# A change to a kernel

A Trainium2 kernel in Tile. Each change is traced through the code before it is run; then its result is given, and at the end why.

## The inputs

From the reference program:

~~~python
D_MODEL = 2048
BATCH = 1
SEQ = 256
DEPTH = 1
CHUNK = 64
HG_HEADS = 8
HG_DK = 128
HG_DV = 128
HG_WIDTH = HG_HEADS * HG_DV
AT_HEADS = 16
AT_DH = 64
AT_WIDTH = AT_HEADS * AT_DH
LEFT_CHUNKS = 8
BAND = (LEFT_CHUNKS + 1) * CHUNK
REL_CLIP = 256
N_REL = 2 * REL_CLIP + 1
D_FF = 4 * D_MODEL
N_BRANCH = 2
EPS = 1e-6
D_IN = 4 * HG_WIDTH + 3 * AT_WIDTH + N_BRANCH * D_MODEL
SPLIT_POINTS = (HG_WIDTH, 2 * HG_WIDTH, 3 * HG_WIDTH, 4 * HG_WIDTH,
                4 * HG_WIDTH + AT_WIDTH, 4 * HG_WIDTH + 2 * AT_WIDTH, 4 * HG_WIDTH + 3 * AT_WIDTH)
kernel_name = "hybrid_hgrn2_chunkattn_gated_block"
_drawn_inputs = setup_inputs
def setup_inputs(seed: int = 0) -> dict:
    key = jax.random.key(seed)
    ks = jax.random.split(key, 13)
    f32 = jnp.float32
    x = jax.random.normal(ks[0], (BATCH, SEQ, D_MODEL), f32)
    w_in = jax.random.normal(ks[1], (DEPTH, D_MODEL, D_IN), f32) * D_MODEL ** -0.5
    lb_logits = jax.random.normal(ks[2], (DEPTH + 1, HG_WIDTH), f32)
    hg_norm_w = 1.0 + 0.02 * jax.random.normal(ks[3], (DEPTH, HG_DV), f32)
    rel_bias = 0.1 * jax.random.normal(ks[4], (DEPTH, AT_HEADS, N_REL), f32)
    w_branch_a = jax.random.normal(ks[5], (DEPTH, HG_WIDTH, D_MODEL), f32) * HG_WIDTH ** -0.5
    w_branch_b = jax.random.normal(ks[6], (DEPTH, AT_WIDTH, D_MODEL), f32) * AT_WIDTH ** -0.5
    w_out = jax.random.normal(ks[7], (DEPTH, D_MODEL, D_MODEL), f32) * D_MODEL ** -0.5
    norm_mix_w = 1.0 + 0.02 * jax.random.normal(ks[8], (DEPTH, D_MODEL), f32)
    norm_mlp_w = 1.0 + 0.02 * jax.random.normal(ks[9], (DEPTH, D_MODEL), f32)
    w_up = jax.random.normal(ks[10], (DEPTH, D_MODEL, D_FF), f32) * D_MODEL ** -0.5
    w_down = jax.random.normal(ks[11], (DEPTH, D_FF, D_MODEL), f32) * D_FF ** -0.5
    norm_final_w = 1.0 + 0.02 * jax.random.normal(ks[12], (D_MODEL,), f32)
    return {"x": x, "w_in": w_in, "lb_logits": lb_logits, "hg_norm_w": hg_norm_w,
            "rel_bias": rel_bias, "w_branch_a": w_branch_a, "w_branch_b": w_branch_b,
            "w_out": w_out, "norm_mix_w": norm_mix_w, "norm_mlp_w": norm_mlp_w,
            "w_up": w_up, "w_down": w_down, "norm_final_w": norm_final_w}
def setup_inputs(seed=0):
    import zlib
    import numpy as np
    out = dict(_drawn_inputs(seed))
    spreads = {}
    factors = {'hg_norm_w': 21.624,
     'rel_bias': 44.645,
     'norm_mix_w': 5.431,
     'norm_mlp_w': 14.59,
     'norm_final_w': 24.835}
    for name, (base, spread) in spreads.items():
        noise = np.random.default_rng([zlib.crc32(name.encode()), seed]).standard_normal(out[name].shape)
        drawn = base * np.exp(spread * noise) if base else spread * noise
        out[name] = __import__('jax').numpy.asarray(drawn.astype(out[name].dtype))
    for name, factor in factors.items():
        out[name] = (out[name] * factor).astype(out[name].dtype)
    return out
~~~

## The kernel

This version passes the check below.

~~~python
from contextlib import ExitStack
import concourse.bass as bass
import concourse.tile as tile
from concourse import mybir
from concourse._compat import with_exitstack
from concourse.masks import make_identity
F32 = mybir.dt.float32
F32R = mybir.dt.float32r
I32 = mybir.dt.int32
AF = mybir.ActivationFunctionType
ALU = mybir.AluOpType
AX = mybir.AxisListType
PSUM = bass.MemoryType.PSUM
P = 128
T = 256
NM = T // P
D = 2048
KD = D // P
FF = 8192
NC = 512
CH = 64
EPS = 1e-6
HG = 1024
DK = 128
NH = 4
NEG = -1e30
LN_MIN = 2.0 ** -64
C_HQ, C_HF, C_AQ, C_AK, C_GA, C_GB = 0, HG, 2 * HG, 3 * HG, 4 * HG, 4 * HG + D
C_HI, C_HG, C_AV = 0, HG, 2 * HG
def bc(ap, pos, n):
    dims = [list(d) for d in ap.ap]
    dims.insert(pos, [0, n])
    return bass.AP(tensor=ap.tensor, offset=ap.offset, ap=dims)
def rev(ap):
    (p, n), (step, size) = ap.ap
    return bass.AP(tensor=ap.tensor, offset=ap.offset + (size - 1) * step, ap=[[p, n], [-step, size]])
@with_exitstack
def tile_hybrid_block(
    ctx: ExitStack,
    tc: tile.TileContext,
    x, x_t, cols, w_in_t, w_in_n, hg_norm_w, rel_bias, w_branch_a, w_branch_b,
    w_out, w_up, w_down, norm_final_w, out,
):
    nc = tc.nc
    x, out = x[0], out[0]
    rel_bias = rel_bias[0]
    const = ctx.enter_context(tc.tile_pool(name="const", bufs=1))
    apool = ctx.enter_context(tc.tile_pool(name="apool", bufs=8))
    small = ctx.enter_context(tc.tile_pool(name="small", bufs=4))
    wpool_cm = tc.tile_pool(name="wpool", bufs=1)
    wpool = wpool_cm.__enter__()
    ps_cms = [tc.tile_pool(name=n, bufs=2, space=PSUM) for n in ("ps_acc", "ps_tp", "ps_sm")]
    ps_acc, ps_tp, ps_sm = [cm.__enter__() for cm in ps_cms]
    vt = const.tile([P, 48], F32, name="vt")
    nc.scalar.dma_start(vt, cols)
    wmix, wmlp = vt[:, 0:16], vt[:, 16:32]
    ident = const.tile([P, P], F32, name="ident")
    make_identity(nc, ident)
    ones = const.tile([P, 1], F32, name="ones")
    nc.gpsimd.memset(ones, 1.0)
    warm = const.tile([P, P], F32, name="warm")
    ps_warm = ps_sm.tile([P, P], F32, name="ps_warm", tag="sm")
    with tc.high_priority(offset=10000):
        nc.vector.memset(warm, 0.0)
        for _ in range(12):
            nc.tensor.matmul(ps_warm, warm, warm, start=True, stop=True)
    mhalf = const.tile([P, 32], F32, name="mhalf")
    nc.gpsimd.memset(mhalf[:, 0:4], -0.5)
    room = small.tile([P, 8], F32, name="room", tag="room", bufs=1)
    nc.gpsimd.memset(room, 0.0)
    def split(hi, lo, src, copy=None):
        (copy or nc.scalar.copy)(hi, src)
        nc.vector.tensor_tensor(lo, src, hi.bitcast(F32), op=ALU.subtract)
    def rsqrt(dst, ssq, n, width):
        ms = small.tile([P, width], F32, name="ms", tag=f"ms{width}")
        nc.vector.tensor_scalar(ms, ssq, 1.0 / n, EPS, op0=ALU.mult, op1=ALU.add)
        nc.gpsimd.tensor_tensor(dst, ms, mhalf[:, :width], op=ALU.pow)
    def new_act(what):
        return apool.tile([P, 4, 2, T], F32R, name=f"act_{what}", tag="act")
    def transpose4(src, what):
        tp = ps_tp.tile([P, 4, P], F32, name=f"tp_{what}", tag="tp")
        for j in range(4):
            nc.tensor.transpose(tp[:, j, :], src[:, j * P:(j + 1) * P], ident)
        return tp
    def weights(w, n0, nkt, ncols, what, pieces=None, kt0=0, beside=0):
        kpr = 4 * NC // ncols
        half = kpr // 2
        pieces = list(pieces or ())
        for k0 in range(0, nkt, kpr):
            raw = wpool.tile([P, 4 * NC], F32, name=f"raw_{what}_{k0}", tag="raw", bufs=3)
            narrow = w.shape[-1] < ncols
            if narrow:
                nb, k8 = ncols // T, (kt0 + k0) % 8
                nc.sync.dma_start(raw.rearrange("p (c a n) -> p c a n", c=nb, n=T),
                                  w[n0 // T:n0 // T + nb, (kt0 + k0) // 8, :, k8:k8 + kpr, :].rearrange("c p a n -> p c a n"))
                raw = raw.rearrange("p (c a n) -> p a c n", c=nb, n=T)
            else:
                raw = raw.rearrange("p (a n) -> p a n", n=ncols)
            def load(a, n):
                (nc.scalar if k0 + a < beside else nc.sync).dma_start(raw[:, a:a + n, :], w[n0 // ncols, (kt0 + k0) // kpr, :, a:a + n, :])
            if not pieces and not narrow:
                load(0, kpr)
            for i in range(0, kpr, half):
                wh = wpool.tile([P, 2 * NC], F32R, name=f"wh_{what}_{k0 + i}", tag="wh", bufs=4)
                wl = wpool.tile([P, 2 * NC], F32R, name=f"wl_{what}_{k0 + i}", tag="wl", bufs=4)
                wh = wh.rearrange("p (a n) -> p a n", n=ncols)
                wl = wl.rearrange("p (a n) -> p a n", n=ncols)
                a = 0
                while a < half:
                    n = pieces.pop(0) if pieces else half
                    if n < half:
                        load(i + a, n)
                    with tc.high_priority(offset=2000):
                        dst = [w_[:, a:a + n].rearrange("p a (c n) -> p a c n", n=T) if narrow else w_[:, a:a + n]
                               for w_ in (wh, wl)]
                        split(*dst, raw[:, i + a:i + a + n], nc.vector.tensor_copy if n == 1 and not beside else None)
                    for j in range(a, a + n):
                        yield k0 + i + j, wh[:, j, :], wl[:, j, :]
                    a += n
    def new_acc(what):
        return ps_acc.tile([P, 2, NC], F32, name=f"acc_{what}", tag="acc")
    def gemm(lhs, w, n0, nkt, what, tail=0, kt0=0):
        acc = [new_acc(f"{what}_{m}")[:, 0, :] for m in range(NM)] if tail else new_acc(what)
        part = (lambda m: acc[m]) if tail else (lambda m: acc[:, m, :])
        def mm(m, kt, wh, wl):
            h = lhs[kt // 4][:, kt % 4, 0, m * P:(m + 1) * P]
            lo = lhs[kt // 4][:, kt % 4, 1, m * P:(m + 1) * P]
            nc.tensor.matmul(part(m), h, wh, start=kt == 0, stop=False)
            nc.tensor.matmul(part(m), h, wl, start=False, stop=False)
            nc.tensor.matmul(part(m), lo, wh, start=False, stop=kt == nkt - 1)
        held = []
        for kt, wh, wl in weights(w, n0, nkt, NC, what, kt0=kt0):
            if kt >= nkt - tail:
                held.append((kt, wh, wl))
                continue
            for m in range(NM):
                mm(m, kt, wh, wl)
        for m in range(NM):
            for a in held:
                mm(m, *a)
        return acc
    def gemm_t(rhs, w, n0, nkt, what):
        acc = new_acc(what)
        for a in weights(w, n0, nkt, T, what):
            mm_t(acc, rhs, nkt, *a)
        return acc
    def mm_t(acc, rhs, nkt, kt, wh, wl):
        r = rhs[kt // 4][:, kt % 4]
        for cb in range(2):
            c = slice(cb * P, (cb + 1) * P)
            if kt:
                nc.tensor.matmul(acc[:, cb, 0:T], wl[:, c], r[:, 0, :], start=False, stop=False)
            nc.tensor.matmul(acc[:, cb, :], wh[:, c], r.rearrange("p u t -> p (u t)"),
                             start=kt == 0, stop=kt == nkt - 1)
            if kt == 0:
                nc.tensor.matmul(acc[:, cb, 0:T], wl[:, c], r[:, 0, :], start=False, stop=False)
    def add_parts(dst, acc):
        with tc.high_priority(offset=2000):
            nc.scalar.copy(dst, acc[:, :, T:])
            nc.vector.tensor_tensor(dst, acc[:, :, 0:T], dst, op=ALU.add)
    hpool_cm = tc.tile_pool(name="hpool", bufs=1, reuse_waits="tile")
    hp = hpool_cm.__enter__()
    def h2(what, bufs=10):
        return hp.tile([P, 2, T], F32, name=what, tag="h2", bufs=bufs)
    xT = [new_act(f"x{c}") for c in range(4)]
    accs = [new_acc("hf0"), new_acc("hq0")]
    ws = [weights(w_in_t, C_HF, KD, T, "hf0", (1, 1) + (2,) * 7),
          weights(w_in_t, C_HQ, KD, T, "hq0", (1, 1) + (2,) * 7, beside=4)]
    steps = [1, 1] + [2] * (KD // 2 - 1)
    starts = [sum(steps[:i]) for i in range(len(steps))]
    xsq = small.tile([P, NM], F32, name="xsq", tag="xsq", bufs=1)
    def squares(m):
        xr = apool.tile([P, D], F32, name=f"xr{m}", tag="act")
        nc.sync.dma_start(xr, x[m * P:(m + 1) * P, :])
        nc.scalar.activation(xr, xr, AF.Square, accum_out=xsq[:, m:m + 1])
    done = [0, 0]
    for kt, n in zip(starts, steps):
        c, a = kt // 4, kt % 4
        xw = h2(f"xw{kt}")[:, :n]
        nc.sync.dma_start(xw, x_t[:, kt:kt + n, :])
        with tc.high_priority(offset=2000):
            for j in range(n):
                g, hi = wmix[:, kt + j:kt + j + 1], xT[c][:, a + j, 0, :]
                if kt < 2:
                    nc.vector.tensor_scalar(hi, xw[:, j, :], g, None, op0=ALU.mult)
                else:
                    nc.scalar.activation(hi, xw[:, j, :], AF.Copy, scale=g)
                nc.vector.scalar_tensor_tensor(xT[c][:, a + j, 1, :], xw[:, j, :], g, hi.bitcast(F32),
                                               op0=ALU.mult, op1=ALU.subtract)
        for i in range(2):
            while done[i] < kt + n:
                mm_t(accs[i], xT, KD, *next(ws[i]))
                done[i] += 1
    def rows(factors, what):
        wide = small.tile([P, NM, P], F32, name=f"wide_{what}", tag="wide", bufs=2)
        nc.vector.tensor_copy(wide, bc(factors, 2, P))
        tp = ps_tp.tile([P, NM, P], F32, name=f"tp_{what}", tag="tp")
        for m in range(NM):
            nc.tensor.transpose(tp[:, m, :], wide[:, m, :], ident)
        r = const.tile([P, T], F32, name=f"rows_{what}")
        nc.vector.tensor_copy(r, tp.rearrange("p m t -> p (m t)"))
        return r
    l0, l1 = vt[:, 32:40], vt[:, 40:48]
    lb = const.tile([P, 8], F32, name="lb")
    omlb = const.tile([P, 8], F32, name="omlb")
    lm = const.tile([P, 8], F32, name="lm")
    e01 = const.tile([P, 2, 8], F32, name="e01")
    nc.vector.tensor_tensor(lm, l0, l1, op=ALU.max)
    nc.vector.tensor_tensor(e01[:, 0, :], l0, lm, op=ALU.subtract)
    nc.vector.tensor_tensor(e01[:, 1, :], l1, lm, op=ALU.subtract)
    nc.scalar.activation(e01, e01, AF.Exp)
    nc.vector.tensor_tensor(lm, e01[:, 0, :], e01[:, 1, :], op=ALU.add)
    nc.vector.reciprocal(lm, lm)
    nc.vector.tensor_tensor(lb, e01[:, 0, :], lm, op=ALU.mult)
    nc.vector.tensor_scalar(omlb, lb, -1.0, 1.0, op0=ALU.mult, op1=ALU.add)
    def band(v, pattern, top):
        nc.gpsimd.memset(v, 1.0)
        nc.gpsimd.affine_select(v, v, pattern=pattern, compare_op=ALU.is_ge,
                                fill=0.0, base=0, channel_multiplier=1)
        nc.gpsimd.affine_select(v, v, pattern=[[-k, n] for k, n in pattern], compare_op=ALU.is_ge,
                                fill=0.0, base=top - 1, channel_multiplier=-1)
    LEVELS = (2, 8, 32)
    mask1 = const.tile([P, 64], F32, name="mask1")
    band(mask1, [[-2, 64]], 1)
    masks = const.tile([P, len(LEVELS), 192], F32, name="masks")
    for i, B in enumerate(LEVELS):
        v = masks[:, i, :].rearrange("p (n k b) -> p n k b", k=6, b=B)
        for k0, k1 in ((0, 3), (3, 5), (5, 6)):
            band(v[:, :, k0:k1, :], [[-4 * B, 32 // B], [-B, k1 - k0], [0, B]], B)
    reset = const.tile([P, 2 * T], F32, name="reset")
    nc.gpsimd.memset(reset, 1.0)
    nc.gpsimd.memset(reset.rearrange("p (c t) -> p c t", t=CH)[:, :, 0:1], 0.0)
    hgw = const.tile([P, DK], F32, name="hgw")
    nc.gpsimd.dma_start(hgw, bass.AP(tensor=hg_norm_w.tensor, offset=hg_norm_w.offset, ap=[[0, P], [1, DK]]))
    c128 = const.tile([P, 2, 4], F32, name="c128")
    nc.gpsimd.memset(c128, 1.0)
    f0, z0 = h2("f0"), h2("zq0")
    add_parts(f0, accs[0])
    add_parts(z0, accs[1])
    acc_f1 = gemm_t(xT, w_in_t, C_HF + T, KD, "hf1")
    for m in range(NM):
        squares(m)
    rstd = const.tile([P, NM], F32, name="rstd")
    rsqrt(rstd, xsq, D, NM)
    rstd_t = rows(rstd, "rstd")
    rstd8_t = const.tile([P, T], F32, name="rstd8_t")
    nc.vector.tensor_scalar(rstd8_t, rstd_t, 0.125, None, op0=ALU.mult)
    f1, z1 = h2("f1"), h2("zq1")
    add_parts(f1, acc_f1)
    add_parts(z1, gemm_t(xT, w_in_t, C_HQ + T, KD, "hq1"))
    def z_t(col, what, dst, factor, acc=None):
        add_parts(dst, acc or gemm_t(xT, w_in_t, col, KD, what))
        nc.vector.tensor_tensor(dst, dst, bc(factor, 1, 2), op=ALU.mult)
        return dst
    def hf_pair(u, f):
        nc.vector.tensor_tensor(f, f, bc(rstd_t, 1, 2), op=ALU.mult)
        nc.scalar.activation(f, f, AF.Sigmoid)
        for h in range(2):
            hh = 2 * u + h
            nc.vector.tensor_scalar(f[:, h, :], f[:, h, :], omlb[:, hh:hh + 1], lb[:, hh:hh + 1],
                                    op0=ALU.mult, op1=ALU.add)
        kk = h2(f"kk{u}")
        nc.vector.tensor_scalar(kk, f, -1.0, 1.0, op0=ALU.mult, op1=ALU.add)
        nc.vector.tensor_scalar(f, f, LN_MIN, None, op0=ALU.max)
        lg = h2(f"lg{u}")
        nc.scalar.activation(lg, f, AF.Ln)
        b = h2(f"b{u}")
        nc.vector.tensor_tensor_scan(b.rearrange("p h t -> p (h t)"), reset,
                                     lg.rearrange("p h t -> p (h t)"), 0.0, ALU.mult, ALU.add)
        return f, kk, b
    def hq_pair(u, z, g):
        nc.vector.tensor_tensor(z, z, bc(rstd_t, 1, 2), op=ALU.mult)
        s = h2(f"sq{u}")
        nc.scalar.activation(s, z, AF.Sigmoid)
        q = hp.tile([P, 2, NM, 192], F32, name=f"q{u}", tag="q", bufs=2)
        half = lambda a: a.rearrange("p h (m t) -> p h m t", t=P)
        nc.vector.scalar_tensor_tensor(q[:, :, :, 0:P], half(z), DK ** -0.5, half(s), op0=ALU.mult, op1=ALU.mult)
        odd = lambda a: a.rearrange("p h m (j u) -> p h m j u", u=2)[:, :, :, :, 1]
        for h in range(2):
            nc.vector.tensor_tensor(q[:, h, :, P:], odd(q[:, :, :, 0:P])[:, h], odd(half(g))[:, h], op=ALU.mult)
        return q
    def v_chunk(g):
        acc = gemm(xT, w_in_n, C_HI + g * NC, KD, f"hi{g}")
        vs = []
        for m in range(NM):
            v = hp.tile([P, NC], F32, name=f"v{g}{m}", tag="tok", bufs=5)
            nc.scalar.activation(v, acc[:, m, :], AF.Copy, scale=rstd[:, m:m + 1])
            vs.append(v)
        return vs
    def hg_chunk(g):
        acc = gemm(xT, w_in_n, C_HG + g * NC, KD, f"hg{g}")
        gws = []
        for m in range(NM):
            s = hp.tile([P, NC], F32, name=f"gw{g}{m}", tag="tok", bufs=5)
            nc.scalar.activation(s, acc[:, m, :], AF.Sigmoid, scale=rstd[:, m:m + 1])
            nc.vector.scalar_tensor_tensor(s, acc[:, m, :], rstd[:, m:m + 1], s, op0=ALU.mult, op1=ALU.mult)
            s3 = s.rearrange("p (h d) -> p h d", d=DK)
            nc.vector.tensor_tensor(s3, s3, bc(hgw, 1, NH), op=ALU.mult)
            gws.append(s)
        return gws
    def hgrn_scores(n, kk, b, q):
        sd = hp.tile([P, 2, NM, P], F32, name=f"sd{n}", tag="sd", bufs=2)
        for h in range(2):
            ps = ps_sm.tile([P, NM, 192], F32, name=f"ps{n}_1{h}", tag="sm")
            for m in range(NM):
                nc.tensor.matmul(ps[:, m, :], kk[:, h, m * P:(m + 1) * P], q[:, h, m, :], start=True, stop=True)
            nc.vector.tensor_tensor(sd[:, h], ps[:, :, 0:P], bc(ident, 1, NM), op=ALU.mult)
            nc.vector.copy_predicated(sd[:, h].rearrange("p m (j u) -> p m j u", u=2)[:, :, :, 1],
                                      bc(mask1.bitcast(I32), 1, NM), ps[:, :, P:])
        for i, B in enumerate(LEVELS):
            npar = 2 * T // (4 * B)
            blocks = lambda a: a.rearrange("p h t -> p (h t)").rearrange("p (n v b) -> p n v b", v=4, b=B)
            bv = blocks(b)
            end = bv[:, :, :, B - 1]
            el = hp.tile([P, npar, 4, B], F32, name=f"el{n}_{B}", tag="e", bufs=2)
            nc.vector.tensor_tensor(el, bc(end, 3, B), bv, op=ALU.subtract)
            nc.scalar.activation(el, el, AF.Exp)
            kl = hp.tile([P, npar, 4, B], F32, name=f"kl{n}_{B}", tag="kl", bufs=3)
            nc.vector.tensor_tensor(kl, blocks(kk), el, op=ALU.mult)
            er = hp.tile([P, npar, 4, B], F32, name=f"er{n}_{B}", tag="e", bufs=2)
            rr = small.tile([P, npar, 4], F32, name=f"rr{n}_{B}", tag=f"rr{B}", bufs=2)
            if B < CH // 2:
                nc.vector.tensor_tensor(er[:, :, 1:4, :], bv[:, :, 1:4, :], bc(end[:, :, 0:3], 3, B), op=ALU.subtract)
                nc.scalar.activation(er[:, :, 1:4, :], er[:, :, 1:4, :], AF.Exp)
                nc.vector.tensor_tensor(rr[:, :, 1:3], end[:, :, 1:3], end[:, :, 0:2], op=ALU.subtract)
                nc.scalar.activation(rr[:, :, 1:3], rr[:, :, 1:3], AF.Exp)
            else:
                two = lambda a, j: a.rearrange("p n (w j) b -> p n w j b", j=2)[:, :, :, j, :]
                nc.vector.tensor_tensor(two(er, 1), two(bv, 1), bc(two(bv, 0)[:, :, :, B - 1], 3, B), op=ALU.subtract)
                nc.scalar.activation(two(er, 1), two(er, 1), AF.Exp)
                nc.scalar.activation(two(er, 0), two(bv, 0), AF.Exp)
                nc.vector.tensor_copy(rr, er[:, :, :, B - 1])
            qr = hp.tile([P, npar, 6, B], F32, name=f"qr{n}_{B}", tag="qr", bufs=2)
            wide = lambda a, k: a.rearrange("p (a n) k b -> p a n (k b)", n=32 // B)[:, :, :, k]
            qv = q[:, :, :, 0:P].rearrange("p h m t -> p (h m) t").rearrange("p a (n w) -> p a n w", w=4 * B)
            nc.vector.tensor_tensor(wide(qr, slice(0, 3 * B)), qv[:, :, :, B:], wide(er, slice(B, 4 * B)), op=ALU.mult)
            nc.vector.tensor_tensor(qr[:, :, 3:5, :], qr[:, :, 1:3, :], bc(rr[:, :, 1:3], 3, B), op=ALU.mult)
            nc.vector.tensor_tensor(qr[:, :, 5, :], qr[:, :, 4, :], bc(rr[:, :, 1], 2, B), op=ALU.mult)
            klf = kl.rearrange("p n v b -> p (n v b)")
            qrf = qr.rearrange("p n k b -> p (n k b)")
            for h in range(2):
                ps = ps_sm.tile([P, NM, 192], F32, name=f"ps{n}_{B}{h}", tag="sm")
                for m in range(NM):
                    a = 2 * h + m
                    nc.tensor.matmul(ps[:, m, :], klf[:, a * P:(a + 1) * P], qrf[:, a * 192:(a + 1) * 192],
                                     start=True, stop=True)
                dst = sd[:, h].rearrange("p m (n w) -> p m n w", w=4 * B)
                src = ps.rearrange("p m (n w) -> p m n w", w=6 * B)
                mask = masks[:, i, :].rearrange("p (n w) -> p n w", w=6 * B).bitcast(I32)
                for d0, k0, k1 in ((1, 0, 3), (2, 3, 5), (3, 5, 6)):
                    k = slice(k0 * B, k1 * B)
                    nc.vector.copy_predicated(dst[:, :, :, d0 * B:], bc(mask[:, :, k], 1, NM), src[:, :, :, k])
        heads = lambda a: a.rearrange("p (h m) v b -> p h m v b", m=NM)
        r = rr.rearrange("p (h m) v -> p h m v", m=NM)
        r0, r1 = r[:, :, 0, :], r[:, :, 1, :]
        d128 = small.tile([P, 2, 4], F32, name=f"d128{n}", tag="d128", bufs=2)
        nc.vector.tensor_copy(c128[:, :, 2], r0[:, :, 3])
        nc.vector.tensor_tensor(c128[:, :, 1], r0[:, :, 2], r0[:, :, 3], op=ALU.mult)
        nc.vector.tensor_tensor(c128[:, :, 0], c128[:, :, 1], r0[:, :, 1], op=ALU.mult)
        nc.vector.tensor_copy(d128[:, :, 1], r1[:, :, 0])
        nc.vector.tensor_tensor(d128[:, :, 2], r1[:, :, 0], r1[:, :, 1], op=ALU.mult)
        nc.vector.tensor_tensor(d128[:, :, 3], d128[:, :, 2], r1[:, :, 2], op=ALU.mult)
        kc = hp.tile([P, 2, 4, 32], F32, name=f"kc{n}", tag="kc", bufs=1)
        nc.vector.tensor_tensor(kc, heads(kl)[:, :, 0], bc(c128, 3, 32), op=ALU.mult)
        ql = hp.tile([P, 2, 4, 32], F32, name=f"ql{n}", tag="ql", bufs=1)
        nc.vector.tensor_tensor(ql[:, :, 0, :], q[:, :, 1, 0:32], heads(er)[:, :, 1, 0, :], op=ALU.mult)
        nc.vector.tensor_tensor(ql[:, :, 1:4, :], heads(qr)[:, :, 1, 0:3, :], bc(d128[:, :, 1:4], 3, 32), op=ALU.mult)
        ps = ps_sm.tile([P, 2, P], F32, name=f"ps{n}_128", tag="sm")
        for h in range(2):
            nc.tensor.matmul(ps[:, h, :], kc[:, h].rearrange("p v b -> p (v b)"),
                             ql[:, h].rearrange("p v b -> p (v b)"), start=True, stop=True)
        so = hp.tile([P, 2, P], F32, name=f"so{n}", tag="so", bufs=2)
        nc.scalar.copy(so, ps)
        return sd, so
    ya = []
    def hgrn_out(g, h0, sc, vs, gws):
        sd, so = sc
        n = f"{g}{h0}"
        hi, lo = ya[g][:, :, 0, :], ya[g][:, :, 1, :]
        os = []
        for m in range(NM):
            po = ps_sm.tile([P, 2, DK], F32, name=f"po{n}{m}", tag="sm")
            for h in range(2):
                c = slice((h0 + h) * DK, (h0 + h + 1) * DK)
                if m:
                    nc.tensor.matmul(po[:, h, :], so[:, h, :], vs[0][:, c], start=True, stop=False)
                nc.tensor.matmul(po[:, h, :], sd[:, h, m, :], vs[m][:, c], start=m == 0, stop=True)
            o = hp.tile([P, 2, DK], F32, name=f"o{n}{m}", tag="o", bufs=4)
            sq = hp.tile([P, 2, DK], F32, name=f"osq{n}{m}", tag="osq", bufs=1)
            s2 = small.tile([P, 2], F32, name=f"os{n}{m}", tag="os")
            nc.scalar.activation(sq, po, AF.Square)
            nc.vector.tensor_reduce(s2, sq, axis=AX.X, op=ALU.add)
            ro = small.tile([P, 2], F32, name=f"ro{n}{m}", tag="ro")
            rsqrt(ro, s2, DK, 2)
            for h in range(2):
                c = slice((h0 + h) * DK, (h0 + h + 1) * DK)
                nc.vector.scalar_tensor_tensor(o[:, h, :], po[:, h, :], ro[:, h:h + 1], gws[m][:, c],
                                               op0=ALU.mult, op1=ALU.mult)
            os.append(o)
        def finish():
            for m in range(NM):
                tp = ps_tp.tile([P, 2, P], F32, name=f"tpo{n}{m}", tag="tp")
                for h in range(2):
                    nc.tensor.transpose(tp[:, h, :], os[m][:, h, :], ident)
                split(hi[:, h0:h0 + 2, m * P:(m + 1) * P], lo[:, h0:h0 + 2, m * P:(m + 1) * P], tp)
        return finish
    def fq(u):
        if u == 0:
            f, z = f0, z0
        elif u == 1:
            f, z = f1, z1
        else:
            f, z = h2(f"f{u}"), h2(f"zq{u}")
            add_parts(f, gemm_t(xT, w_in_t, C_HF + u * T, KD, f"hf{u}"))
            add_parts(z, gemm_t(xT, w_in_t, C_HQ + u * T, KD, f"hq{u}"))
        g, kk, b = hf_pair(u, f)
        return kk, b, hq_pair(u, z, g)
    out0 = out1 = None
    for g in range(2):
        ya.append(new_act(f"ya{g}"))
        u = 2 * g
        a0 = fq(u)
        if out1:
            out1()
        a1 = fq(u + 1)
        vs = v_chunk(g)
        s0 = hgrn_scores(u, *a0)
        gws = hg_chunk(g)
        s1 = hgrn_scores(u + 1, *a1)
        out0 = hgrn_out(g, 0, s0, vs, gws)
        def out1(g=g, s1=s1, vs=vs, gws=gws, out0=out0):
            finish = hgrn_out(g, 2, s1, vs, gws)
            out0()
            finish()
    acc_q0 = gemm_t(xT, w_in_t, C_AQ, KD, "aq00")
    out1()
    hpool_cm.__exit__(None, None, None)
    bpool_cm = tc.tile_pool(name="bpool", bufs=1, reuse_waits="tile")
    bp = bpool_cm.__enter__()
    yb = []
    def qk_chunk(col, what, factor, acc=None):
        return z_t(col, what, bp.tile([P, 2, T], F32, name=f"{what}T", tag="qk", bufs=6), factor, acc)
    def attn_head(g, j, pr, qT, kT):
        hd = g * 8 + 2 * pr + j
        r = slice(64 * j, 64 * j + 64)
        bias = bp.tile([P, T], F32, name=f"bias{hd}", tag="bias", bufs=3)
        rb = rel_bias[hd]
        nc.gpsimd.dma_start(bias, bass.AP(tensor=rb.tensor, offset=rb.offset + P + 1, ap=[[1, P], [1, T]]))
        nc.gpsimd.memset(bias[0:CH, 0:CH], NEG)
        ps = ps_sm.tile([P, 3 * P], F32, name=f"s{hd}", tag="sm")
        nc.tensor.matmul(ps[:, 0:P], qT[r, 0:P], kT[r, 0:P], start=True, stop=True)
        nc.tensor.matmul(ps[:, P:], qT[r, P:T], kT[r, :], start=True, stop=True)
        s = bp.tile([P, 3 * P], F32, name=f"sb{hd}", tag="s", bufs=2)
        nc.vector.tensor_tensor(s[:, 0:P], ps[:, 0:P], rev(bias[:, 0:P]), op=ALU.add)
        nc.vector.tensor_tensor(s[:, P:], ps[:, P:], rev(bias), op=ALU.add)
        mx = small.tile([P, 2], F32, name=f"mx{hd}", tag="mx")
        nc.vector.tensor_reduce(mx[:, 0:1], s[:, 0:P], axis=AX.X, op=ALU.max, negate=True)
        nc.vector.tensor_reduce(mx[:, 1:2], s[:, P:], axis=AX.X, op=ALU.max, negate=True)
        sums = small.tile([P, 2], F32, name=f"sum{hd}", tag="sums")
        nc.scalar.activation(s[:, 0:P], s[:, 0:P], AF.Exp, bias=mx[:, 0:1], accum_out=sums[:, 0:1])
        nc.scalar.activation(s[:, P:], s[:, P:], AF.Exp, bias=mx[:, 1:2], accum_out=sums[:, 1:2])
        rs = small.tile([P, 2], F32, name=f"rs{hd}", tag="rs")
        nc.vector.reciprocal(rs, sums)
        tp = ps_tp.tile([P, 3, P], F32, name=f"tpp{hd}", tag="tp")
        for i in range(3):
            nc.tensor.transpose(tp[:, i, :], s[:, i * P:(i + 1) * P], ident)
        pt = bp.tile([P, 3, P], F32, name=f"pt{hd}", tag="pt", bufs=4)
        nc.scalar.copy(pt, tp)
        return pt, rs
    def attn_values(g, pr, hds, vs):
        hi, lo = yb[g][:, :, 0, :], yb[g][:, :, 1, :]
        po = ps_sm.tile([P, NM, 2, 64], F32, name=f"pa{g}{pr}", tag="sm")
        for j, (pt, rs) in enumerate(hds):
            c = slice(P * pr + 64 * j, P * pr + 64 * j + 64)
            nc.tensor.matmul(po[:, 0, j, :], pt[:, 0, :], vs[0][:, c], start=True, stop=True)
            nc.tensor.matmul(po[:, 1, j, :], pt[:, 1, :], vs[0][:, c], start=True, stop=False)
            nc.tensor.matmul(po[:, 1, j, :], pt[:, 2, :], vs[1][:, c], start=False, stop=True)
        o = bp.tile([P, NM, 2, 64], F32, name=f"oa{g}{pr}", tag="oa", bufs=2)
        for j, (pt, rs) in enumerate(hds):
            for m in range(NM):
                nc.vector.tensor_scalar(o[:, m, j, :], po[:, m, j, :], rs[:, m:m + 1], None, op0=ALU.mult)
        def finish():
            tp = ps_tp.tile([P, NM, P], F32, name=f"tpa{g}{pr}", tag="tp")
            for m in range(NM):
                nc.tensor.transpose(tp[:, m, :], o[:, m].rearrange("p j d -> p (j d)"), ident)
            split(hi[:, pr, :], lo[:, pr, :], tp.rearrange("p m t -> p (m t)"))
        return finish
    def gate_chunk(col, what):
        acc = gemm(xT, w_in_t, col, KD, what)
        gate = []
        for m in range(NM):
            s = bp.tile([P, NC], F32, name=f"gate_{what}{m}", tag="gate", bufs=16)
            nc.scalar.activation(s, acc[:, m, :], AF.Sigmoid, scale=rstd[:, m:m + 1])
            gate.append(s)
        return gate
    for g in range(2):
        qT = [qk_chunk(C_AQ + g * NC + i * T, f"aq{g}{i}", rstd8_t, None if g or i else acc_q0) for i in range(2)]
        kT = [qk_chunk(C_AK + g * NC + i * T, f"ak{g}{i}", rstd_t) for i in range(2)]
        acc = gemm(xT, w_in_n, C_AV + g * NC, KD, f"av{g}")
        vs = []
        for m in range(NM):
            v = bp.tile([P, NC], F32, name=f"av{g}{m}", tag="av", bufs=4)
            nc.scalar.activation(v, acc[:, m, :], AF.Copy, scale=rstd[:, m:m + 1])
            vs.append(v)
        yb.append(new_act(f"yb{g}"))
        hds, fin = None, None
        for pr in range(5):
            last, lastfin = hds, fin
            if pr < 4:
                hds = [attn_head(g, j, pr, qT[pr // 2][:, pr % 2, :], kT[pr // 2][:, pr % 2, :]) for j in range(2)]
            if last:
                fin = attn_values(g, pr - 1, last, vs)
            if lastfin:
                lastfin()
        fin()
    ga = [gate_chunk(C_GA + n * NC, f"ga{n}") for n in range(4)]
    gb = [gate_chunk(C_GB + n * NC, f"gb{n}") for n in range(4)]
    mT = []
    def turn(n):
        mT.append(new_act(f"m{n}"))
        hi, lo = mT[n][:, :, 0, :], mT[n][:, :, 1, :]
        for m in range(NM):
            tp = transpose4(ga[n][m], f"m{n}{m}")
            split(hi[:, :, m * P:(m + 1) * P], lo[:, :, m * P:(m + 1) * P], tp)
    for n in range(4):
        for y, w, gate, what in ((ya, w_branch_a, ga[n], "ba"), (yb, w_branch_b, gb[n], "bb")):
            acc = gemm(y, w, n * NC, 8, f"{what}{n}")
            for m in range(NM):
                nc.vector.tensor_tensor(gate[m], acc[:, m, :], gate[m], op=ALU.mult)
            if what == "ba" and n:
                turn(n - 1)
        for m in range(NM):
            nc.vector.tensor_tensor(ga[n][m], ga[n][m], gb[n][m], op=ALU.add)
    turn(3)
    bpool_cm.__exit__(None, None, None)
    wpool_cm.__exit__(None, None, None)
    for cm in ps_cms[::-1]:
        cm.__exit__(None, None, None)
    mp = ctx.enter_context(tc.tile_pool(name="mpool", bufs=1, reuse_waits="tile"))
    RT, WB, TB = 8, 6, 9
    sp = ctx.enter_context(tc.tile_pool(name="spool", bufs=1, reuse_waits="tile"))
    ps_k = ctx.enter_context(tc.tile_pool(name="ps_k", bufs=7, space=PSUM, reuse_waits="tile"))
    ps_tp = ctx.enter_context(tc.tile_pool(name="ps_tp2", bufs=1, space=PSUM, reuse_waits="tile"))
    def piece(w, n0, kt, q, what):
        raw = sp.tile([P, 2 * NC], F32, name=f"raw_{what}", tag="rt", bufs=RT)
        if w.shape[-1] < NC:
            nb = NC // T
            src = w[n0 // T:n0 // T + nb, kt // 8, :, kt % 8:kt % 8 + q, :].rearrange("c p a n -> p c a n")
            nc.sync.dma_start(raw[:, :q * NC].rearrange("p (c a n) -> p c a n", c=nb, n=T), src)
        else:
            nc.sync.dma_start(raw[:, :q * NC].rearrange("p (a n) -> p a n", n=NC), w[n0 // NC, kt // 4, :, kt % 4:kt % 4 + q, :])
        return raw[:, :q * NC]
    def parts(raw, w, q, what):
        made = [sp.tile([P, 2 * NC], F32R, name=f"{n}_{what}", tag=n, bufs=WB)[:, :q * NC] for n in ("wh", "wl")]
        dst, src = made, raw
        if w.shape[-1] < NC:
            dst = [t.rearrange("p (a c n) -> p a c n", a=q, n=T) for t in made]
            src = raw.rearrange("p (c a n) -> p a c n", a=q, n=T)
        with tc.high_priority(offset=2000):
            split(dst[0], dst[1], src)
        return [t.rearrange("p (a n) -> p a n", a=q) for t in made]
    def bank(what):
        return ps_k.tile([P, NC], F32, name=f"acc_{what}", tag="k")
    def mm3(acc, hi, lo, wh, wl, first, last):
        nc.tensor.matmul(acc, hi, wh, start=first, stop=False)
        nc.tensor.matmul(acc, hi, wl, start=False, stop=False)
        nc.tensor.matmul(acc, lo, wh, start=False, stop=last)
    def lhs_of(lhs, kt, m):
        return [lhs[kt // 4][:, kt % 4, u, m * P:(m + 1) * P] for u in range(2)]
    def gemm2(lhs, w, n0, what, kt0=0, tail=0):
        acc = [bank(f"{what}{m}") for m in range(NM)]
        held = []
        def mm(m, k, wh, wl):
            for a in range(2):
                mm3(acc[m], *lhs_of(lhs, k + a, m), wh[:, a], wl[:, a], k + a == 0, k + a == KD - 1)
        for k in range(0, KD, 2):
            ps = (k, *parts(piece(w, n0, kt0 + k, 2, f"{what}{k}"), w, 2, f"{what}{k}"))
            if k >= KD - tail:
                held.append(ps)
                continue
            for m in range(NM):
                mm(m, *ps)
        for m in range(NM):
            for ps in held:
                mm(m, *ps)
        return acc
    def combos(lhs, n, what):
        full = []
        for j in range(2):
            f = mp.tile([P, n, T], F32, name=f"full_{what}{j}", tag="full", bufs=2)
            nc.vector.tensor_tensor(f, lhs[j][:, :n, 0, :].bitcast(F32), lhs[j][:, :n, 1, :].bitcast(F32), op=ALU.add)
            full.append(f)
        a11, a21 = full[0][:, :, :P], full[0][:, :, P:]
        a12, a22 = full[1][:, :, :P], full[1][:, :, P:]
        made = {}
        s = {i: mp.tile([P, n, P], F32, name=f"s{i}_{what}", tag="tmp", bufs=TB) for i in (5, 2, 4, 7)}
        nc.vector.tensor_tensor(s[5], a22, a21, op=ALU.subtract)
        nc.vector.scalar_tensor_tensor(s[2], s[5], -1.0, a11, op0=ALU.mult, op1=ALU.subtract)
        nc.vector.tensor_tensor(s[4], a12, s[2], op=ALU.add)
        nc.vector.tensor_tensor(s[7], a11, a21, op=ALU.subtract)
        for i in (5, 7, 2, 4):
            t = mp.tile([P, n, 2, P], F32R, name=f"S{i}_{what}", tag=f"S{i}", bufs=1)
            split(t[:, :, 0, :], t[:, :, 1, :], s[i])
            made[i] = t
        return made
    def gemm_s(lhs, S, w, n0, groups, what, kt0=0, between=None):
        n1 = n0 + NC
        b = {i: bank(f"{what}p{i}") for i in ("1", "5", "7", "6", "11", "12", "21")}
        j = 0
        nS = sum(groups)
        for q in groups:
            B = {}
            for i, (n, k) in {"22": (n1, 4 + j), "12": (n1, j), "11": (n0, j), "21": (n0, 4 + j)}.items():
                B[i] = piece(w, n, kt0 + k, q, f"{what}{i}_{j}")
            def add(dst, a, c):
                with tc.high_priority(offset=2000):
                    nc.vector.tensor_tensor(B[dst], B[a], B[c], op=ALU.add)
            def product(i, lh, src, n):
                wh, wl = parts(B[src], w, q, f"{what}{n}_{j}")
                for a in range(q):
                    mm3(b[i], *lh(j + a), wh[:, a], wl[:, a], j + a == 0, i in "1567" and j + a == nS - 1)
            def of(m, jj):
                return lambda k: lhs_of(lhs, k + 4 * jj, m)
            def comb(i):
                return lambda k: [S[i][:, k, u, :] for u in range(2)]
            product("1", of(0, 0), "11", "p1")
            product("12", comb(4), "22", "p3")
            add("22", "12", "22")
            add("12", "11", "12")
            product("5", comb(5), "12", "p5")
            product("7", comb(7), "22", "p7")
            add("11", "22", "11")
            product("6", comb(2), "11", "p6")
            product("11", of(0, 1), "21", "p2")
            add("21", "11", "21")
            product("21", of(1, 1), "21", "p4")
            j += q
        tmp = lambda n: mp.tile([P, NC], F32, name=f"{n}_{what}", tag="tmp", bufs=TB)
        s1, X, W, Y, Z = (tmp(n) for n in ("s1", "sx", "sw", "sy", "sz"))
        nc.scalar.copy(s1, b["1"])
        nc.vector.tensor_tensor(X, b["6"], s1, op=ALU.add)
        nc.vector.tensor_tensor(W, b["5"], X, op=ALU.add)
        nc.vector.tensor_tensor(Y, b["7"], X, op=ALU.add)
        nc.vector.tensor_tensor(Z, b["7"], W, op=ALU.add)
        if between:
            between()
        b["22"] = bank(f"{what}p8")
        rest = []
        for k, stop in ((nS, 4), (4 + nS, KD)):
            while k < stop:
                q = 1 if k % 2 else 2
                rest.append((k, q))
                k += q
        for k, q in rest:
            end = k + q == KD
            for n in range(2):
                wh, wl = parts(piece(w, n0 + n * NC, kt0 + k, q, f"{what}r{n}_{k}"), w, q, f"{what}r{n}_{k}")
                for m in range(NM):
                    i = "12"[m] + "12"[n]
                    for a in range(q):
                        mm3(b[i], *lhs_of(lhs, k + a, m), wh[:, a], wl[:, a], i == "22" and (k, a) == (nS, 0), end and a == q - 1)
        return [(0, 0, b["11"], s1, ALU.add), (1, 0, b["21"], Y, ALU.add), (0, 1, b["12"], W, ALU.subtract), (1, 1, b["22"], Z, ALU.subtract)]
    groups = (2,)
    h1 = [[None] * NM for _ in range(4)]
    ssq2 = small.tile([P, NM, 4], F32, name="ssq2", tag="ssq2")
    hT = []
    for n in range(4):
        for m in range(NM):
            t = mp.tile([P, NC], F32, name=f"h1_{n}_{m}", tag="h1", bufs=8)
            nc.scalar.dma_start(t, x[m * P:(m + 1) * P, n * NC:(n + 1) * NC])
            h1[n][m] = t
        acc = gemm2(mT, w_out, n * NC, f"wo{n}")
        hT.append(new_act(f"h{n}"))
        hi, lo = hT[n][:, :, 0, :], hT[n][:, :, 1, :]
        for m in range(NM):
            t = h1[n][m]
            nc.vector.tensor_tensor(t, acc[m], t, op=ALU.add)
            tp = transpose4(t, f"h{n}{m}")
            tmp = mp.tile([P, 4, P], F32, name=f"hw_{n}_{m}", tag="tmp", bufs=TB)
            nc.vector.tensor_tensor(tmp, tp, bc(wmlp[:, 4 * n:4 * n + 4], 2, P), op=ALU.mult)
            split(hi[:, :, m * P:(m + 1) * P], lo[:, :, m * P:(m + 1) * P], tmp)
            junk = mp.tile([P, NC], F32, name=f"hsq_{n}_{m}", tag="tmp", bufs=TB)
            nc.scalar.activation(junk, t, AF.Square, accum_out=ssq2[:, m, n:n + 1])
        if n == 1:
            S = combos(hT, sum(groups), "h")
    ssum2 = small.tile([P, NM], F32, name="ssum2", tag="ssum")
    nc.vector.tensor_reduce(ssum2, ssq2, axis=AX.X, op=ALU.add)
    rstd2 = const.tile([P, NM], F32, name="rstd2")
    rsqrt(rstd2, ssum2, D, NM)
    ssq3 = small.tile([P, NM, 4], F32, name="ssq3", tag="ssq3")
    ssum3 = small.tile([P, NM], F32, name="ssum3", tag="ssum")
    rstd3 = const.tile([P, NM], F32, name="rstd3")
    NQ = 4
    for qd in range(NQ):
        last = qd == NQ - 1
        uT = []
        pend = []
        def turn():
            c, rs = pend.pop(0)
            uT.append(new_act(f"u{qd}{c}"))
            hi, lo = uT[-1][:, :, 0, :], uT[-1][:, :, 1, :]
            for m in range(NM):
                tp = transpose4(rs[m], f"u{qd}{c}{m}")
                split(hi[:, :, m * P:(m + 1) * P], lo[:, :, m * P:(m + 1) * P], tp)
        for c in range(0, 4, 2):
            rs = {}
            for m, n, acc, t, op in gemm_s(hT, S, w_up, qd * (FF // NQ) + c * NC, groups, f"up{qd}{c}",
                                           between=lambda: [turn() for _ in list(pend)]):
                with tc.high_priority(offset=2000):
                    nc.vector.tensor_tensor(t, acc, t, op=op)
                nc.scalar.activation(t, t, AF.Relu, scale=rstd2[:, m:m + 1])
                nc.scalar.activation(t, t, AF.Square)
                rs[m, n] = t
            for n in range(2):
                pend.append((c + n, [rs[m, n] for m in range(NM)]))
        while pend:
            turn()
        if last:
            wf = apool.tile([P, D], F32, name="wf", tag="act")
            nc.scalar.dma_start(wf, bass.AP(tensor=norm_final_w.tensor, offset=norm_final_w.offset, ap=[[0, P], [1, D]]))
        for n in range(4):
            end = last and n == 3
            acc = gemm2(uT, w_down, n * NC, f"dn{qd}{n}", kt0=qd * KD, tail=8 if end else 0)
            for m in range(NM):
                t = h1[n][m]
                nc.vector.tensor_tensor(t, acc[m], t, op=ALU.add)
                if not last:
                    continue
                junk = mp.tile([P, NC], F32, name=f"ysq_{n}_{m}", tag="tmp", bufs=TB)
                nc.scalar.activation(junk, t, AF.Square, accum_out=ssq3[:, m, n:n + 1])
                if not end:
                    nc.vector.tensor_tensor(t, t, wf[:, n * NC:(n + 1) * NC], op=ALU.mult)
                    continue
                nc.vector.tensor_reduce(ssum3[:, m:m + 1], ssq3[:, m, :], axis=AX.X, op=ALU.add)
                rsqrt(rstd3[:, m:m + 1], ssum3[:, m:m + 1], D, 1)
                f = rstd3[:, m:m + 1]
                for i in range(4):
                    t = h1[i][m]
                    if i == 3:
                        nc.vector.scalar_tensor_tensor(t, t, f, wf[:, i * NC:(i + 1) * NC], op0=ALU.mult, op1=ALU.mult)
                    elif i == 2:
                        nc.vector.tensor_scalar(t, t, f, None, op0=ALU.mult)
                    else:
                        nc.scalar.activation(t, t, AF.Copy, scale=f)
                    (nc.sync if i % 2 else nc.scalar).dma_start(out[m * P:(m + 1) * P, i * NC:(i + 1) * NC], t)
_INS = ["x", "x_t", "cols", "w_in_t", "w_in_n", "hg_norm_w", "rel_bias", "w_branch_a", "w_branch_b", "w_out",
        "w_up", "w_down", "norm_final_w"]
_OUTS = [((1, 256, 2048), "float32")]
def kernel(**inputs):
    import numpy as _np
    import concourse.bacc as _bacc
    import concourse.tile as _tile
    from concourse import mybir as _mybir
    from concourse.bass_utils import run_bass_kernel_spmd as _run
    nc = _bacc.Bacc("TRN2", target_bir_lowering=False, num_devices=1)
    arrays, args = {}, []
    inputs = {n: _np.asarray(a) for n, a in inputs.items()}
    inputs["x_t"] = inputs["x"][0].T.reshape(16, 128, 256).transpose(1, 0, 2)
    inputs["cols"] = _np.concatenate([inputs[n].reshape(16, 128).T for n in ("norm_mix_w", "norm_mlp_w", "lb_logits")], 1)
    def tiles(w, ncols):
        k, n = w.shape
        kpr = 4 * NC // ncols
        return w.reshape(k // (P * kpr), kpr, P, n // ncols, ncols).transpose(3, 0, 2, 1, 4)
    w = inputs["w_in"][0]
    inputs["w_in_t"] = tiles(_np.concatenate([w[:, 0:2 * HG], w[:, 4 * HG:6 * HG], w[:, 7 * HG:]], 1), T)
    inputs["w_in_n"] = tiles(_np.concatenate([w[:, 2 * HG:4 * HG], w[:, 6 * HG:7 * HG]], 1), NC)
    for name, ncols in (("w_branch_a", T), ("w_branch_b", T), ("w_out", NC), ("w_up", T), ("w_down", NC)):
        inputs[name] = tiles(inputs[name][0], ncols)
    for name in _INS:
        a = _np.ascontiguousarray(inputs[name])
        arrays[f"in_{name}_dram"] = a
        args.append(nc.dram_tensor(f"in_{name}_dram", a.shape, _mybir.dt.from_np(a.dtype), kind="ExternalInput").ap())
    for i, (shape, dtype) in enumerate(_OUTS):
        dt = _mybir.dt.from_np(_np.dtype(dtype))
        args.append(nc.dram_tensor(f"out_{i}_dram", shape, dt, kind="ExternalOutput").ap())
    with _tile.TileContext(nc) as tc:
        tile_hybrid_block(tc, *args)
    r = _run(nc, [arrays], core_ids=[0])
    got = tuple(r.results[0][f"out_{i}_dram"] for i in range(len(_OUTS)))
    return got[0]
~~~

## The check

Each version is built for the chip and then run in the instruction-level simulator with its race detector on. The run must end, and the outputs must be finite and agree with the reference within bounds. A version can fail by a data race, a semaphore race, a deadlock, NaN or inf, wrong values, a read of memory that it has not written, or a refusal by the build. The simulator fills memory that was never written with NaN and refuses most reads of bytes that still belong to an earlier tile. Tile gives a tile its slot at its first write; tiles of one tag take their slots in the order in which the code first writes them, while other ready work may be reordered; a deadlock over slots is found when the kernel is built.

## Change 1, to the kernel above

~~~diff
--- before.py
+++ after.py
@@ -599,11 +599,11 @@
         nc.vector.tensor_tensor(s[4], a12, s[2], op=ALU.add)
         nc.vector.tensor_tensor(s[7], a11, a21, op=ALU.subtract)
         for i in (5, 7, 2, 4):
-            t = mp.tile([P, n, 2, P], F32R, name=f"S{i}_{what}", tag=f"S{i}", bufs=1)
+            t = mp.tile([P, n, 2, P], F32R, name=f"S{i}_{what}", tag=f"S{i}{what[0]}", bufs=1)
             split(t[:, :, 0, :], t[:, :, 1, :], s[i])
             made[i] = t
         return made
-    def gemm_s(lhs, S, w, n0, groups, what, kt0=0, between=None):
+    def gemm_s(lhs, S, w, n0, groups, what, kt0=0, between=None, fold=None):
         n1 = n0 + NC
         b = {i: bank(f"{what}p{i}") for i in ("1", "5", "7", "6", "11", "12", "21")}
         j = 0
@@ -642,6 +642,9 @@
         nc.vector.tensor_tensor(W, b["5"], X, op=ALU.add)
         nc.vector.tensor_tensor(Y, b["7"], X, op=ALU.add)
         nc.vector.tensor_tensor(Z, b["7"], W, op=ALU.add)
+        if fold:
+            for m, n, t, op in ((0, 0, s1, ALU.add), (1, 0, Y, ALU.add), (0, 1, W, ALU.subtract), (1, 1, Z, ALU.subtract)):
+                nc.vector.tensor_tensor(t, t, fold(m, n), op=op)
         if between:
             between()
         b["22"] = bank(f"{what}p8")
@@ -660,7 +663,7 @@
                     for a in range(q):
                         mm3(b[i], *lhs_of(lhs, k + a, m), wh[:, a], wl[:, a], i == "22" and (k, a) == (nS, 0), end and a == q - 1)
         return [(0, 0, b["11"], s1, ALU.add), (1, 0, b["21"], Y, ALU.add), (0, 1, b["12"], W, ALU.subtract), (1, 1, b["22"], Z, ALU.subtract)]
-    groups = (2,)
+    groups, dgroups = (2,), (2,)
     h1 = [[None] * NM for _ in range(4)]
     ssq2 = small.tile([P, NM, 4], F32, name="ssq2", tag="ssq2")
     hT = []
@@ -687,6 +690,17 @@
     nc.vector.tensor_reduce(ssum2, ssq2, axis=AX.X, op=ALU.add)
     rstd2 = const.tile([P, NM], F32, name="rstd2")
     rsqrt(rstd2, ssum2, D, NM)
+    def down(uT, Su, qd, last):
+        for n0 in (0, 2):
+            if last and n0:
+                for n in (2, 3):
+                    acc = gemm2(uT, w_down, n * NC, f"dn{qd}{n}", kt0=qd * KD, tail=8 if n == 3 else 0)
+                    for m in range(NM):
+                        yield n, m, acc[m], None, None
+                continue
+            for m, n, acc, t, op in gemm_s(uT, Su, w_down, n0 * NC, dgroups, f"dn{qd}{n0}", kt0=qd * KD,
+                                           fold=lambda m, n: h1[n0 + n][m]):
+                yield n0 + n, m, acc, t, op
     ssq3 = small.tile([P, NM, 4], F32, name="ssq3", tag="ssq3")
     ssum3 = small.tile([P, NM], F32, name="ssum3", tag="ssum")
     rstd3 = const.tile([P, NM], F32, name="rstd3")
@@ -702,10 +716,16 @@
             for m in range(NM):
                 tp = transpose4(rs[m], f"u{qd}{c}{m}")
                 split(hi[:, :, m * P:(m + 1) * P], lo[:, :, m * P:(m + 1) * P], tp)
+        Su = {}
+        def turns():
+            while pend:
+                turn()
+            if len(uT) == 2:
+                Su.update(combos(uT, sum(dgroups), f"u{qd}"))
         for c in range(0, 4, 2):
             rs = {}
             for m, n, acc, t, op in gemm_s(hT, S, w_up, qd * (FF // NQ) + c * NC, groups, f"up{qd}{c}",
-                                           between=lambda: [turn() for _ in list(pend)]):
+                                           between=turns):
                 with tc.high_priority(offset=2000):
                     nc.vector.tensor_tensor(t, acc, t, op=op)
                 nc.scalar.activation(t, t, AF.Relu, scale=rstd2[:, m:m + 1])
@@ -713,17 +733,18 @@
                 rs[m, n] = t
             for n in range(2):
                 pend.append((c + n, [rs[m, n] for m in range(NM)]))
-        while pend:
-            turn()
+        turns()
         if last:
             wf = apool.tile([P, D], F32, name="wf", tag="act")
             nc.scalar.dma_start(wf, bass.AP(tensor=norm_final_w.tensor, offset=norm_final_w.offset, ap=[[0, P], [1, D]]))
-        for n in range(4):
-            end = last and n == 3
-            acc = gemm2(uT, w_down, n * NC, f"dn{qd}{n}", kt0=qd * KD, tail=8 if end else 0)
-            for m in range(NM):
-                t = h1[n][m]
-                nc.vector.tensor_tensor(t, acc[m], t, op=ALU.add)
+        for n, m, acc, t, op in down(uT, Su, qd, last):
+                end = last and n == 3
+                r = h1[n][m]
+                if t is not None:
+                    nc.vector.tensor_tensor(r, acc, t, op=op)
+                else:
+                    nc.vector.tensor_tensor(r, acc, r, op=ALU.add)
+                t = r
                 if not last:
                     continue
                 junk = mp.tile([P, NC], F32, name=f"ysq_{n}_{m}", tag="tmp", bufs=TB)
~~~

### Trace

1. The hunks, in order.
 - `combos`: the S tag goes from `S{i}` to `S{i}{what[0]}`, in pool `mp`, `bufs=1`.
 - `gemm_s` signature: gains `fold=None`.
 - `gemm_s` body: with `fold`, four in-place VectorE ops on `s1, Y, W, Z` (tag `tmp`) reading `h1` tiles.
 - `groups, dgroups = (2,), (2,)`.
 - New generator `down`: `gemm_s` on `w_down` for column pairs 0-1 and 2-3, and `gemm2` for columns 2 and 3 of the last quarter.
 - `turns`: drains `pend`, then builds `Su` when `len(uT) == 2`, touching tags `full`, `tmp`, `S5u/S7u/S2u/S4u`. It is passed as `between` and called once after the c loop.
 - The consumer loop: adds into `h1[n][m]` from five-tuples.

2. Tags. The first call is `combos(hT, sum(groups), "h")`, so `what[0]` is "h". The new calls use `f"u{qd}"`, so "u". Each i in (5, 7, 2, 4) now has two tags with one slot each. One S tile is `[P, 2, 2, P]` in F32R: 2*2*128*4 = 2048 bytes per partition. Eight tags take 16384 bytes where four took 8192. Does the new 8192 fit? `mp` and `sp` stay open to the end beside `const`, `apool` and `small`, so the sum is needed.

3. The sum, per partition, with small tiles rounded up to 32 bytes.
 - `const`: vt 192, ident 512, ones 32, warm 512, mhalf 128, rows_rstd 1024, lb/omlb/lm 96, e01 64, mask1 256, masks 2304, reset 2048, hgw 512, c128 32, rstd 32, rstd8_t 1024, rstd2 32, rstd3 32. Total 8832.
 - `apool`: 4*2*256*4 = 8192, times 8 = 65536.
 - `small`: room 32, ms2 and ms1 256, xsq 32, wide 2048, rr2 2048, rr8 512, rr32 128, d128 64, os and ro 256, mx, sums and rs 384, ssq2, ssum and ssq3 384. Total 6144.
 - `mp`: h1 8*2048 = 16384, tmp 9*2048 = 18432, full 2*2048 = 4096, S 16384. Total 55296.
 - `sp`: rt 8*4096 = 32768, wh 6*4096 = 24576, wl 24576. Total 81920.
 - Sum: 8832 + 65536 + 6144 + 55296 + 81920 = 217728 bytes. The version before has 209536.

4. The limit. The Trainium skill's SBUF page gives 224 KiB active per partition on trn2, less 16 KiB of DMA-descriptor scratch, about 208 KiB = 212992 bytes. The old total leaves 3456 bytes; the new one is 4736 bytes over. Could rounding explain it? Dropping all 32-byte padding saves under 1 KiB (about 100 bytes in `const`, about 800 in `small`), so the excess stays above 3.5 KiB. Could closed pools help? `wpool`, `hpool` and `bpool` are exited before `mp` opens, and they are not in the sum. `RT, WB, TB = 8, 6, 9` is unaltered by the diff, so nothing was given back for the 8 KiB. The allocation does not fit.

5. Fold arithmetic. The returned list adds `s1` and `Y`, and subtracts `W` and `Z`. With fold, `s1 + h1` gives acc + s1 + h1; `W - h1` under subtract gives acc - W + h1. Both are the residual update. The `fold` lambda reads `n0` while the generator is still in that iteration, so `h1[n0 + n]` is the right tile. All fold operands are in SBUF on VectorE, one quadrant start; legal.

6. Weight indexing. `w_down` has width 512, so `piece` takes the second branch. For qd=0, n0=0: pieces at k=0 and k=4, q=2, columns 0 and 512: `kt % 4` is 0, run 0:2. The rest loop goes 2, 4 exclusive, then 6 to 16 by 2; `kt % 4` is 0 or 2, within 4. For qd=3, kt0=48, kt//4 runs to 15 of 16. In range.

7. `turns`. At c=0 `pend` is empty and `uT` empty, so no combos. At c=2 two entries drain, `len(uT) == 2`, and `Su` is built from `uT[0]`, `uT[1]`. The closing call drains two more, `len` is 4, no second build. `Su` is therefore written before `down` reads it in each of the four quarters.

8. Slots of `tmp` (9). At c=2 the four held results of c=0 plus `s1, X, W, Y, Z` make nine. `turn` reads and frees four, X frees after Z is formed, then combos takes four: at most nine. The `act` tag: four h and four u make eight; `wf` follows the last read of `hT`. No slot cycle appears.

9. PSUM. `gemm_s` takes seven banks, and p8 takes the slot of p1, whose reader `s1` copy precedes it. In `down`, the next `gemm_s` waits on banks that the consumer reads as each tuple is yielded. This closes.

10. The last quarter. n = 0 and 1 come through `gemm_s`, then 2 and 3 through `gemm2`; `end` comes at n=3, after every `ssq3` column of that m is written. This closes too.

11. Weighing. The dataflow, algebra and slots hold up. The fault is space: eight S tags alongside the unaltered buffers come to 217728 bytes against about 212992. It is met at build, before anything runs, on every schedule. The one reservation is that the limit is given as approximate, yet the excess is more than 4 KiB. The forecast is a build refusal for lack of SBUF.

Verdict before the run: the build refuses it (chance of passing: 12 in 100).

### Result

The version was refused by the build.

~~~text
ValueError: Not enough space for pool "spool" with 80 kb per partition, max_allocated=0 in MemoryType.SB. There was 75.21875 kb per partition left
  Pool allocated at kernel.py:541
  line 798, in kernel: tile_hybrid_block(tc, *args)
~~~

## Trying a fix

Steps 3 and 4 found this. The message's 80 kb is `spool`, and 75.21875 kb is what was left: 4.78125 kb short. The new S tags must stay, since `S` and `Su` live together. Lowering `RT` by two returns 8 kb; by one, only 4 kb.

~~~diff
--- before.py
+++ after.py
@@ -538,5 +538,5 @@
         cm.__exit__(None, None, None)
     mp = ctx.enter_context(tc.tile_pool(name="mpool", bufs=1, reuse_waits="tile"))
-    RT, WB, TB = 8, 6, 9
+    RT, WB, TB = 6, 6, 9
     sp = ctx.enter_context(tc.tile_pool(name="spool", bufs=1, reuse_waits="tile"))
     ps_k = ctx.enter_context(tc.tile_pool(name="ps_k", bufs=7, space=PSUM, reuse_waits="tile"))
~~~

`spool` falls to 72 kb against 75.21875 kb, leaving 3.21875 kb. The new risk is a cycle over tag `rt`: `gemm_s` holds four pieces in `B` at once, so six slots leave two for later loads, and `gemm2` frees a piece at its split. The nine `tmp` slots and seven banks also suffice by count. What stays open is a slot or value fault in `down` that the refusal hid; the algebra and indexing speak against it. Chance of passing: 88 in 100.

The patched version passed the check.

The run confirms that the pools now fit and that six `rt` slots cause no deadlock under this schedule; the patched version was not run on a chip. For the check the patch cures the fault. It gives up two buffers of weight prefetch and keeps the whole change. By the printed sizes, `WB` at 5 would also free 8 kb, and five slots would still cover the four pairs that `gemm2` with `tail=8` holds at once. That was not run.

## Why change 1 failed

The deciding rule is the message's: a pool must fit in the space left per partition beside the pools still open. The Trainium skill's SBUF page gives the approximate budget. Before the change one slot for each of the four S tags was enough, because `combos` ran only on `hT`; that kept `mp` 8192 bytes smaller, and `sp` fitted at its full size.

On a chip. The build refuses this version, so no program exists and nothing reaches a chip.

The trace in hindsight. Steps 2 to 4 decided it: the doubled S tags, then the sum against the limit. Step 4's "4736 bytes over" is false: 81920 - 77024 = 4896. Its "leaves 3456 bytes" is false too: 3.21875 kb is 3296. Both are off by 160 bytes, from the approximate 208 KiB limit or an uncounted item. Step 8's "X frees after Z is formed" is false: `Z` reads `b["7"]` and `W`, and the last reader of `X` is the op that writes `Y`. The refusal did not test steps 5 to 10. The patched version keeps that dataflow and passes, which agrees with their conclusions without testing each one alone.

To carry over. When a change splits a pool tag in two, multiply the added slots by their bytes and add up every pool open at the same time against the space left. Where the margin is a few KiB, check that the buffers given back together cover the shortfall.
